# A change to a kernel

A Trainium2 kernel in raw Bass. Each change is traced through the code before it is run; then its result is given, and at the end why.

## The inputs

From the reference program:

~~~python
D_MODEL = 1024
BATCH = 1
SEQ = 256
DEPTH = 2
MEM_LEN = 256
Q_BLOCK = 128
RMS_EPS = 1e-6
SSM_WIDTH = D_MODEL // 2
SSM_GROUP = 16
SSM_GROUPS = SSM_WIDTH // SSM_GROUP
SSM_STATE = 64
SB_HEADS = 8
SB_HEAD_DIM = 64
SB_WIDTH = SB_HEADS * SB_HEAD_DIM
DA_HEADS = 4
DA_QK_DIM = 64
DA_V_DIM = 2 * DA_QK_DIM
DA_QK_WIDTH = DA_HEADS * 2 * DA_QK_DIM
DA_WIDTH = DA_HEADS * DA_V_DIM
ROT_DIM = DA_QK_DIM // 4
ROPE_THETA = 500000.0
N_BRANCH = 3
BRANCH_WIDTH = 512
XA_HEADS = 4
XA_HEAD_DIM = 128
XA_WIDTH = XA_HEADS * XA_HEAD_DIM
MLP_HIDDEN = 4 * D_MODEL
IN_SPLITS = (SSM_WIDTH, SB_WIDTH, SB_WIDTH, SB_WIDTH, DA_QK_WIDTH, DA_QK_WIDTH, DA_WIDTH, N_BRANCH * D_MODEL)
N_IN = sum(IN_SPLITS)
kernel_name = 'hybrid_s5_stickbreak_diffattn_gated'
~~~

The reference program's inputs, by name, type and shape:

~~~text
x: float32 [1, 256, 1024]
mem: float32 [1, 256, 1024]
positions: int32 [1, 256]
norm_mix: float32 [2, 1024]
w_in: float32 [2, 1024, 6656]
ssm_lam_re: float32 [2, 32, 64]
ssm_lam_im: float32 [2, 32, 64]
ssm_log_dt: float32 [2, 32]
ssm_b_re: float32 [2, 32, 64, 16]
ssm_b_im: float32 [2, 32, 64, 16]
ssm_c_re: float32 [2, 32, 16, 64]
ssm_c_im: float32 [2, 32, 16, 64]
ssm_d: float32 [2, 512]
ssm_w_glu: float32 [2, 512, 1024]
diff_lambda: float32 [2, 4, 64]
diff_subln: float32 [2, 128]
w_branch: float32 [2, 3, 512, 1024]
w_out: float32 [2, 1024, 1024]
norm_cross: float32 [2, 1024]
norm_mem: float32 [2, 1024]
w_xq: float32 [2, 1024, 512]
w_xkv: float32 [2, 1024, 1024]
w_xo: float32 [2, 512, 1024]
norm_mlp: float32 [2, 1024]
w_up: float32 [2, 1024, 4096]
w_down: float32 [2, 4096, 1024]
norm_final: float32 [1024]
~~~

## The kernel

This version passes the check below. Parts that the changes do not touch are left out, as marked.

~~~python
import math
from contextlib import ExitStack
import numpy as np
import concourse.bass as bass
from concourse import mybir
ALU = mybir.AluOpType
ACT = mybir.ActivationFunctionType
AX = mybir.AxisListType
F32 = mybir.dt.float32
F32R = mybir.dt.float32r
I32 = mybir.dt.int32
P = 128
DEPTH, D, T = 2, 1024, 256
NT = T // P
KD = D // P
BW = 512
KB = BW // P
HIDDEN = 4 * D
SB_PAIRS, HD = 4, 64
DA_HEADS = 4
XA_HEADS = 4
ROT, ROT_HALF = 16, 8
ROPE_THETA = 500000.0
RMS_EPS = 1e-6
GROUPS, GC, STATES = 32, 16, 64
STILES = GROUPS * STATES // P
BL = 4
NB = T // BL
PC = BL * GC
TAB_STEPS = 6
HALVES = [slice(0, PC), slice(PC, 2 * PC)]
X_PARTS = [slice(0, 2), slice(2, 4), slice(4, 8)]
BIG, NEG = 3.0e38, -1.0e30
TWO_PI = 2 * math.pi
PI_HI = float(np.float32(6.28125))
PI_MID = float(np.float32(TWO_PI - 6.28125))
PI_LO = float(np.float32(TWO_PI - 6.28125 - float(np.float32(TWO_PI - 6.28125))))
PI_SAFE = float(np.nextafter(np.float32(math.pi), np.float32(0)))
ROUND = 1.5 * 2.0 ** 23
CW = 1024
LO, HI = 7, 4
AHEAD = HI // 2
R_MIX, R_CROSS, R_MEM, R_MLP, R_D, R_SUBLN, R_LRE, R_LIM, R_DT, R_END = 0, 8, 16, 24, 32, 48, 49, 65, 96, 112
def plan():
    units, name = [], {}
    def add(key, *u):
        name[key] = len(units)
        units.append(u)
    def wide(key, mat, kind, c0, n=2):
        for i in range(n):
            if kind == "T":
                add((key, i), mat, "T", KD, 256, 0, c0 + 256 * i)
            else:
                add((key, i), mat, "N", 4, 512, 4 * (i % 2), c0 + 512 * (i // 2))
# ... lines 55 to 74 left out
    def up(g):
        for i in range(2):
            add(("up", g, i), "w_up", "T", KD, 256, 0, 512 * g + 256 * i)
    def down(g):
        for cb in range(2):
            add(("down", g, cb), "w_down", "N", 4, 512, 4 * g, 512 * cb)
    groups = HIDDEN // 512
    up(0)
    for g in range(1, groups):
        up(g)
        down(g - 1)
    down(groups - 1)
    return units, name
UNITS, AT_UNIT = plan()
NU = len(UNITS)
NC = 2 * NU
FIRST = [13, 12]
K_AT = [22, 25]
F_AT = [15, 18, 2 * (AT_UNIT["up", 0, 0] + 13) + 11, 2 * (AT_UNIT["up", 0, 0] + 13) + 14]
MIDWAY = []
def side_stages(l):
    side = {u: [] for u in range(-1, NU)}
    def after(u, *stage):
        side[u].append(stage)
    up0 = AT_UNIT["up", 0, 0]
    if l:
        after(-1, "turn_x", "mix", 0)
        after(-1, "mm_k", 1)
        after(-1, "turn_x", "mix", 1)
    after(-1, "norm", "mix")
    if l == 0:
# ... lines 106 to 109 left out
    for half in range(2):
# ... lines 111 to 118 left out
    def pre(tgt, u):
        after(u["ct"], "p_ct", tgt)
        for r in range(2):
            after(u["cv"][r], "p_cv", tgt, r)
        after(u["b0"], "p_b0", tgt)
        after(u["f"][0], "mm_f", tgt)
        after(u["f"][1], "p_f", tgt)
        for n in range(3):
            after(u["bt"][n], "p_bt", tgt, n)
        for at, k, part in u["ph"]:
            after(at, "p_ph", tgt, k, part)
# ... lines 130 to 197 left out
RANK = {"da_o": -1, "da_t": 1, "sb_p": 0, "da_p": 0, "sb_u": 1, "sb_s": 2, "da_s": 2, "da_c": 3, "da_n": 3,
        "ssm_in": 4, "ssm_out": 6}
SIDES = [side_stages(l) for l in range(DEPTH)]
ACT_PREP_EARLY = set(range(0, 16)) | set(range(AT_UNIT["up", 0, 0], NU))
DVE_PREP_EARLY = set(range(0, 6)) | set(range(AT_UNIT["up", 0, 0], NU))
ACT_EVAC_LAST = set(range(17, 23))
PREP_BEFORE_EVAC = set(range(AT_UNIT["up", 0, 0], NU))
# ... lines 205 to 222 left out
def opens(key):
    if key[0] in ("sv", "dq", "dk", "dv", "xv"):
        return key[1] == 0
    if key[0] == "wout":
        return key[1] % 2 == 0
    if key[0] == "down":
        return key[1] == 0
    return True
def closes(key):
    if key[0] in ("sv", "dq", "dk", "dv", "xv"):
        return key[1] == 1
    if key[0] == "wout":
        return key[1] % 2 == 1
    if key[0] == "down":
        return key[1] == HIDDEN // 512 - 1
    return True
TURN_BANKS = ["X0", "X1", "A2", "A3"]
# ... lines 240 to 254 left out
NORMS = ["mix", "cross", "mlp"]
NORM_SEQ = [(l, n) for l in range(DEPTH) for n in ("mix", "mem", "cross", "mlp") if n != "mem" or l == 0]
KEYS = [None] * NU
for _k, _i in AT_UNIT.items():
    KEYS[_i] = _k
BANKS = ["A0", "A1", "A2", "A3", "T0", "T1", "X0", "X1"]
USES = {b: [] for b in BANKS}
# ... lines 262 to 269 left out
OWN_SIGNAL = ("ssm_out", "sb_p", "da_p")
FULLS = {b: [k for k in USES[b] if not (k[1] in AT_UNIT or k[1] == ("down",) or k[1][0] in OWN_SIGNAL)] for b in BANKS}
class Signal:
    def __init__(self, ctx, nc, name, per_layer, credit=0, step=1, total=None):
        self.sem = ctx.enter_context(nc.semaphore(name))
        self.name, self.per_layer, self.credit, self.step, self.made = name, per_layer, credit, step, 0
        self.total = per_layer * DEPTH if total is None else total
    def value(self, layer, n):
        return layer * (self.per_layer * self.step) + (n * self.step + self.credit)
class Steps:
    def __init__(self, order, layer=None):
        self.order, self.n, self.last, self.layer = order, 0, None, layer
    def mid(self):
        self.n += 1
        self.last = (self.order, self.n)
        return self.order, 1
    def sig(self, signal, n=None):
        signal.made += 1
        n = signal.made - self.layer * signal.per_layer if n is None else n
        self.last = (signal.sem, signal.value(self.layer, n))
        return signal.sem, 1
    def mark(self, milestones):
        milestones.n += 1
        self.last = (milestones.order, milestones.n)
        return milestones.order, 1
    def at(self, signal, n):
        return signal.sem, signal.value(self.layer, n)
    def mine(self):
        return self.last
def hybrid_trunk(nc, a, out):
    with ExitStack() as ctx:
        def sb(name, shape, dt=F32):
            return ctx.enter_context(nc.sbuf_tensor("s_" + name, shape, dt))
        def sem(name):
            return ctx.enter_context(nc.semaphore(name))
        def signal(name, per_layer, credit=0, step=1, total=None):
            s = Signal(ctx, nc, name, per_layer, credit, step, total)
            signals.append(s)
            return s
        def counted(name, total, credit=0, step=1):
            return signal(name, 0, credit, step, total)
# ... lines 311 to 321 left out
        uB = sb("uB", [P, STILES, NB])
# ... lines 323 to 346 left out
        eps = sb("eps", [P, 2])
# ... lines 348 to 354 left out
        xn = gates[:, 0:8, :].rearrange("p (t k) n -> p t (k n)", t=NT)
# ... lines 356 to 368 left out
        uB_flat = uB[:, :, :].rearrange("p i n -> p (i n)")
# ... lines 370 to 376 left out
        def merged(cb):
            return (bT_hi[:, 0:4, :], bT_lo[:, 0:4, :]) if cb == 0 else (hT_hi[:, 4:8, :], hT_lo[:, 4:8, :])
        def macc(cb, j):
            return dv[:, j, :] if cb == 0 else st_y[:, 0, 512 * j:512 * j + 512]
# ... lines 381 to 383 left out
        bank = {b: ctx.enter_context(nc.psum_tensor("p_" + b, [P, 512], F32)) for b in BANKS}
# ... lines 385 to 391 left out
        half_rows = signal("half_rows", len(by_rows))
# ... lines 393 to 427 left out
        NJ = NT * DA_HEADS
# ... lines 429 to 435 left out
        mem_hi, mem_lo = signal("mem_hi", KD // 2), signal("mem_lo", KD // 2)
        xmax_ready, xw_ready = signal("xmax_ready", XA_HEADS), signal("xw_ready", XA_HEADS)
        xo_hi = signal("xo_hi", XA_HEADS)
        NUP = 2 * (HIDDEN // 512)
        up_copied = signal("up_copied", NUP)
        sq_made, hid_hi, hid_ready = signal("sq_made", NUP), signal("hid_hi", NUP), signal("hid_ready", NUP)
        act_order, dve_order, pool_order = sem("act_order"), sem("dve_order"), sem("pool_order")
        pos_landed = sem("pos_landed")
        sp_held = sem("sp_held")
        nf_landed, stored = sem("nf_landed"), sem("stored")
        consts_made, zeroed = sem("consts_made"), sem("zeroed")
        pre_act, pre_dve = sem("pre_act"), sem("pre_dve")
        end_act, end_dve = sem("end_act"), sem("end_dve")
        def full_at(l, b, stage):
            return full[b], FULLS[b].index((l, stage)) + 1
        def before(l, b, use):
            return free[b], USES[b].index((l, use))
        def freed(l, b, use):
            return free[b], USES[b].index((l, use)) + 1
        def chunk_src(g):
            l, c = divmod(g, NC)
            return a["weights"][l, c].rearrange("p (k n) -> p k n", k=UNITS[c // 2][2] // 2)
        def wslot(tile, u):
            return tile.rearrange("p (k n) -> p k n", k=UNITS[u][2] // 2)
        def f32(ap):
            return ap.bitcast(F32)
        gain_row = {"mix": R_MIX, "cross": R_CROSS, "mlp": R_MLP}
        SS, R0, VV, TT, RSTD = (stat[:, 2 * i:2 * i + 2] for i in range(5))
        SS1, SS0V, RMEM = stat[:, 36:38], stat[:, 38:40], stat[:, 64:66]
        dg = [ptmp[:, t * P:t * P + P] for t in range(NT)]
        DNB = [stat[:, 10 + 2 * i:12 + 2 * i] for i in range(2)]
        DMX = stat[:, 14:16]
        DRS = [stat[:, 16 + 2 * i:18 + 2 * i] for i in range(2)]
        DRR, DR2 = stat[:, 20:22], stat[:, 22:23]
        XRS = [stat[:, 24 + 2 * i:26 + 2 * i] for i in range(XA_HEADS)]
        XNB = [stat[:, 32 + 2 * i:34 + 2 * i] for i in range(XA_HEADS)]
        OSS, OR0, OVV, OTT, ORSTD = (stat[:, 40 + 4 * i:44 + 4 * i] for i in range(5))
        GSUB = stat[:, 60:61]
        XSCALE, DSCALE = float(P) ** -0.5, float(HD) ** -0.5
        DT, LD, DEC4, T1, T2 = (small[:, i, :] for i in range(5))
        RDEN, DECAY = DT, LD
        LB1, PART = small[:, 6:8, :], small[:, 8:12, :].rearrange("p (r n) i -> p r n i", r=2)
        TH, THR, COS, SIN = (small[:, i:i + 8, :] for i in (12, 20, 28, 36))
        THA, KK = TH, SIN
        TURN = small[:, 28:44, :].rearrange("p (r n) i -> p r n i", r=2)
        FACTORS = small[:, 44:60, :].rearrange("p (r n) i -> p r n i", r=2)
        RC, RS, RN, R2 = (stat[:, i:i + 2] for i in (66, 68, 70, 72))
        def norm_input(l, which, half, t):
            if which == "mem":
                return rows_landed, 1
            if which == "mix" and l == 0:
                return x_landed, 1
            if which == "mix":
                b = f"A{2 * half + t}"
                return free[b], sum(k[0] < l for k in USES[b])
            if which == "cross":
                return freed(l, f"A{2 * half + t}", ("wout", 2 * half))
            return freed(l, f"A{2 * (1 - half) + t}", ("xo", half))
        def angles(t):
            return 1 + TAB_STEPS + (t == 0)
        def by_place(ap):
            return ap.rearrange("p (k b j) -> p k j b", b=NB, j=BL)
        def by_tile(ap):
            return ap.rearrange("p (k n) -> p k n", n=T)
        def by_block(ap):
            return ap.rearrange("p (k j b) -> p k j b", b=NB, j=BL)
        def rows_done(u, t):
            return (chunk_done, 2 * u + 2) if t else (half_rows, by_rows.index(u) + 1)
        def x_part(t, key):
            cb = {"wout": lambda: key[1] // 2, "xo": lambda: key[1], "down": lambda: key[2]}[key[0]]()
            return x[:, t, 512 * cb:512 * cb + 512]
        def coming(l, u):
            if u < 0:
                return list(range(AHEAD)) if l == 0 else []
            n = l * NU + u + AHEAD
            return [n] if n < DEPTH * NU else []
        u_turn = nc.dram_tensor("u_turn", (DEPTH, BW, T), F32, kind="Internal").ap()
        k_turn = nc.dram_tensor("k_turn", (DEPTH, 2 * GC, STILES, PC), F32, kind="Internal").ap()
        f_turn = nc.dram_tensor("f_turn", (DEPTH, BL, 2, 2 * STILES, STATES), F32, kind="Internal").ap()
        y_turn = nc.dram_tensor("y_turn", (DEPTH, BW, T), F32, kind="Internal").ap()
        block = ctx.enter_context(nc.Block())
        @block.sync
        def _(sp):
            def load_chunk(g):
                if g >= LO:
                    sp.wait_ge(chunk_done.sem, g - LO + 1)
                sp.dma_start(wslot(raw[g % LO][:, :], g % NC // 2), chunk_src(g)).then_inc(raw_landed[g % LO], 16)
            def load(dst, src, landed):
                landed.made += 1
                sp.dma_start(dst, src).then_inc(landed.sem, 16)
            def load_params(t):
                load(col[:, :], a["col"][t], prm_landed)
            def load_matrices(t):
                load(dv[:, :, :], a["ssm_bc"][t], mat_landed)
            def load_b(t):
                load(bt[:, :, :, :], a["ssm_bt"][t], bt_landed)
            def turn_f(t, part, st):
                if part == 0:
                    sp.wait_ge(*st.at(*freed(0, "X0", ("mm_f", t))))
                    for r in range(2):
                        for h in range(2):
                            load(f_turn[t, :, h, STILES * r:STILES * r + STILES, :], fT[PC * r:PC * r + PC, PC * h:PC * h + PC],
                                 f_out)
                else:
                    sp.wait_ge(*st.at(f_out, 4 * (t + 1)))
                    for h in range(2):
                        for j in range(BL):
# ... lines 543 to 545 left out
            def spread_k(l, part, st):
                if part == 0:
                    use = ("mm_k", l)
                    sp.wait_ge(*st.at(*freed(l, stage_banks(use)[0], use)))
                    dst = k_turn[l].rearrange("p (m q) n -> q p m n", q=4)
                    for q in range(4):
                        load(dst[q], kst[32 * q:32 * q + 32, :, :], k_out)
                else:
                    sp.wait_ge(*st.at(k_out, 4))
                    for h in range(2):
                        for j in range(BL):
                            p = PC * h + GC * j
                            load(kt[p:p + GC, :, GC * j:PC], k_turn[l][GC * h:GC * h + GC, :, 0:PC - GC * j], k_in)
            def load_x_t(i):
                k = X_PARTS[i]
                load(x_t[:, k, :], a["x_t"][:, k, :], xt_landed[i])
            def turn_u(l, part, st):
                if part < 2:
                    sp.wait_ge(*st.at(*freed(l, ["A0", "A2"][part], ("u", part))))
                    load(u_turn[l].rearrange("(k p) n -> p k n", p=P)[:, 2 * part:2 * part + 2, :],
                         u_flat[:, 512 * part:512 * part + 512].rearrange("p (k n) -> p k n", n=T), u_out)
                else:
                    sp.wait_ge(*st.at(u_out, 2))
                    src = u_turn[l].rearrange("(i h c) (j b) -> h j c i b", h=2, c=GC, j=BL)
                    for h in range(2):
                        for j in range(BL):
                            p = PC * h + GC * j
                            load(uB[p:p + GC, :, :], src[h, j], u_in)
            def turn_y(l, part, st):
                if part == 0:
                    for i, b in enumerate(("A2", "A0")):
                        sp.wait_ge(*st.at(*freed(l, b, ("ssm_out", 2 * i))))
                    dst = y_turn[l].rearrange("(i h c) (j b) -> h j c i b", h=2, c=GC, j=BL)
                    for h in range(2):
                        for j in range(BL):
                            p = PC * h + GC * j
                            load(dst[h, j], y_flat[p:p + GC, :].rearrange("c (i b) -> c i b", b=NB), y_out)
                else:
                    sp.wait_ge(*st.at(y_out, 2 * BL))
                    load(gl, y_turn[l].rearrange("(k p) n -> p k n", p=P), y_in)
            for l in range(DEPTH):
                st = Steps(None, l)
                for c in range(NC):
# ... lines 589 to 602 left out
                    if l == 0 and c == 2 * AT_UNIT["up", 1, 0]:
                        sp.wait_ge(*st.at(prm_read, 1))
                        sp.wait_ge(*st.at(*freed(l, "A3", ("turn_x", "mlp", 1))))
                        load_params(1)
                    if l == 0 and c == 2 * AT_UNIT["up", 1, 1]:
# ... lines 608 to 615 left out
                        turn_u(l, (16, 17, 24).index(c), st)
                    if c in (2 * (FIRST[l] + 6) + 9, 2 * (FIRST[l] + 6) + 12):
                        turn_y(l, int(c == 2 * (FIRST[l] + 6) + 12), st)
                    if l == 0 and c == 2 * AT_UNIT[("gate", 0), 0]:
                        sp.wait_ge(*st.at(s_ready, KB))
                        load(mem_raw, a["mem"][0].rearrange("(t p) d -> p t d", p=P), rows_landed)
                        sp.wait_ge(*st.at(lam_made, 1))
                        load(mem_t[:, :, :], a["mem_t"], mem_landed)
            sp.wait_ge(chunk_done.sem, chunk_done.value(DEPTH - 1, 2 * AT_UNIT["up", 2, 0]))
            sp.dma_start(uB_flat, a["norm_final"].partition_broadcast(P))\
              .then_inc(nf_landed, 16)
            for t in range(NT):
                sp.wait_ge(end_dve, 7 + t)
                sp.dma_start(out[0].rearrange("(t p) d -> p t d", p=P)[:, t, :], xn[:, t, :]).then_inc(stored, 16)
            sp.wait_ge(stored, 16 * NT)
        @block.gpsimd
        def _(pool):
            for s in signals:
                if s.credit:
                    pool.sem_inc(s.sem, s.credit)
            nc.gpsimd.memset(kt[:, :, :], 0.0).then_inc(zeroed, 1)
            nc.gpsimd.memset(bN0[:, :, :, :], 0.0).then_inc(zeroed, 1)
            cst = Steps(consts_made)
            nc.gpsimd.memset(ident[:, :], 0.0).then_inc(*cst.mid())
            nc.gpsimd.memset(tri[:, :], 1.0).then_inc(*cst.mid())
# ... lines 641 to 656 left out
            def tt(o, i0, i1, op=ALU.mult):
                return nc.gpsimd.tensor_tensor(o, i0, i1, op)
# ... lines 659 to 665 left out
                def pair(m):
                    return m.unsqueeze(1).broadcast_to([P, 2, STILES])
# ... lines 668 to 680 left out
                def product(o, f, g):
                    tt(o, f, g[:, 0:1, :, :].broadcast_to([P, 2, 2, STILES])).then_inc(*st.mid())
                    tt(PART, f, g[:, 1:2, :, :].broadcast_to([P, 2, 2, STILES])).then_inc(*st.mid())
                    pool.wait_ge(*st.mine())
                    tt(o[:, 0], o[:, 0], PART[:, 1], ALU.subtract).then_inc(*st.mid())
                    ins = tt(o[:, 1], o[:, 1], PART[:, 0], ALU.add)
                    return ins
                def factor(i, n=1, step=1):
                    return FACTORS[:, :, i:i + step * (n - 1) + 1:step, :]
# ... lines 690 to 745 left out
        def _(act):
            def fn(o, i, f=ACT.Copy, **kw):
                return nc.scalar.activation(o, i, f, **kw)
            act.dma_start(x_t[:, X_PARTS[0], :], a["x_t"][:, X_PARTS[0], :]).then_inc(xt_landed[0].sem, 16)
            act.dma_start(col[:, :], a["col"][0]).then_inc(prm_landed.sem, 16)
            act.dma_start(stat[:, 62:64].bitcast(I32), a["positions"]).then_inc(pos_landed, 16)
            xt_landed[0].made += 1
            prm_landed.made += 1
            act.wait_ge(pre_dve, 1)
            for l in range(DEPTH):
# ... lines 756 to 758 left out
                def prep_chunk(g):
                    act.wait_ge(raw_landed[g % LO], 16 * (g // LO + 1))
                    if g >= HI:
                        act.wait_ge(chunk_done.sem, g - HI + 1)
                    fn(w_hi[g % HI][:, :], raw[g % LO][:, :]).then_inc(*st.sig(hi_made, g + 1 - l * NC))
                def prep(u):
                    prep_chunk(2 * u)
                    prep_chunk(2 * u + 1)
                def stats(which, half):
# ... lines 768 to 778 left out
                    if half == 0:
                        fn(SS0V, SS, ACT.Identity, scale=1.0 / D, bias=eps[:, 0:1]).then_inc(*st.mid())
                    else:
                        for t in range(NT):
                            fn(R0[:, t:t + 1], SS1[:, t:t + 1], ACT.Ln, scale=1.0 / D, bias=SS0V[:, t:t + 1])\
                                .then_inc(*st.mid())
                        act.wait_ge(*st.mine())
                        fn(R0, R0, ACT.Exp, scale=-0.5).then_inc(*st.sig(norm_r0))
                def norm(which):
                    if which == "mix" and l:
# ... lines 789 to 800 left out
                    for j, b in enumerate(TURN_BANKS):
                        act.wait_ge(*st.at(*full_at(l, b, ("turn_x", which, j // 2))))
                        for k in (0, 1):
                            fn(hT_hi[:, 2 * j + k, :], bank[b][:, k * T:k * T + T], ACT.Identity,
                               scale=col[:, g + 2 * j + k:g + 2 * j + k + 1]).then_inc(*st.sig(norm_hi))
                def p_dt(t):
                    act.wait_ge(*st.at(prm_landed, t + 1))
                    fn(DT, col[:, R_DT:R_DT + 16], ACT.Exp).then_inc(*st.sig(dt_ready))
                def p_angle(t):
                    act.wait_ge(*st.at(lam_dt, t + 1))
                    fn(DEC4, LD, ACT.Exp, scale=float(BL)).then_inc(*st.mid())
                    act.wait_ge(*st.mine())
                    fn(DECAY, LD, ACT.Exp).then_inc(*st.sig(decay_ready))
                    act.preload_act_table_set("trig_and_small")
                def p_cos(t):
                    act.wait_ge(*st.at(angle_ready, t + 1))
                    n = angles(t)
                    fn(THA[:, 0:n, :], THR[:, 0:n, :], ACT.Abs).then_inc(*st.mid())
                    fn(SIN[:, 0:n, :], THR[:, 0:n, :], ACT.Sin).then_inc(*st.mid())
                    act.wait_ge(*st.mine())
                    fn(COS[:, 0:n, :], THA[:, 0:n, :], ACT.Sin, scale=-1.0, bias=eps[:, 1:2]).then_inc(*st.sig(cs_ready))
                    act.preload_act_table_set("natural_log_exp_and_others")
                def p_f(t):
                    act.wait_ge(*st.at(*full_at(l, "X0", ("mm_f", t))))
                    fn(fT[:, :], bank["X0"][:, 0:P]).then_inc(*st.sig(*freed(l, "X0", ("mm_f", t))))
                def gated(n):
                    for i, bk in ((2, "T0"), (3, "T1")):
                        act.wait_ge(*st.at(*freed(l, bk, (("gate", n), i))))
# ... lines 829 to 834 left out
                    def take(o, bk, use, f=ACT.Copy, done=(chunk_done, 2 * u + 2), **kw):
                        act.wait_ge(*st.at(*done))
                        fn(o, bank[bk][:, :], f, **kw).then_inc(*st.sig(*freed(l, bk, use)))
                    def flat(o):
                        return o.rearrange("p k n -> p (k n)")
# ... lines 840 to 889 left out
                def stage(s):
# ... lines 891 to 924 left out
                    elif kind == "da_o":
                        qt = s[1]
                        act.wait_ge(*st.at(*full_at(l, "X1", s)))
                        fn(bT_hi[:, 8:12, qt * P:qt * P + P], bank["X1"][:, :].rearrange("p (h n) -> p h n", n=P),
                                  ACT.Identity, scale=GSUB).then_inc(*st.sig(da_hi))
                    elif kind == "mem_split":
                        j = s[1]
# ... lines 932 to 960 left out
                def later(s):
                    kind = s[0]
                    if kind == "sb_s":
                        z = z_b[s[1] % 2]
                        act.wait_ge(*st.at(*freed(l, "X0", s)))
                        act.wait_ge(*st.at(*freed(l, "X1", s)))
                        fn(nl, z, ACT.Abs).then_inc(*st.mid())
                        act.wait_ge(*st.mine())
                        fn(nl, nl, ACT.Exp, scale=-1.0).then_inc(*st.mid())
                        act.wait_ge(*st.mine())
                        fn(nl, nl, ACT.Ln, bias=1.0).then_inc(*st.sig(ln_ready))
                    elif kind == "da_s":
                        j = s[1]
                        nk = P * (j // DA_HEADS + 1)
                        act.wait_ge(*st.at(dmax_ready, j + 1))
                        for c in range(2):
                            ins = fn(p_b[j % 2][:, c, 0:nk], p_b[j % 2][:, c, 0:nk], ACT.Exp, scale=DSCALE,
                                     bias=DNB[j % 2][:, c:c + 1], accum_out=DRS[j % 2][:, c:c + 1])
                            ins.then_inc(*st.sig(dexp_ready)) if c else ins.then_inc(*st.mid())
                    elif kind == "da_n":
                        qt = s[1]
                        act.wait_ge(*st.at(oss_ready, qt + 1))
                        fn(OR0, OSS, ACT.Ln, scale=1.0 / P, bias=eps[:, 0:1]).then_inc(*st.mid())
                        act.wait_ge(*st.mine())
                        fn(OR0, OR0, ACT.Exp, scale=-0.5).then_inc(*st.sig(o_r0))
                    elif kind == "gelu":
                        for i, b in enumerate(("A2", "A0")):
                            act.wait_ge(*st.at(y_done, 2 * i + 2))
                            fn(y_flat[:, 512 * i:512 * i + 512], bank[b][:, :], ACT.Gelu_apprx_tanh)\
                                .then_inc(*st.sig(*freed(l, b, ("ssm_out", 2 * i))))
                        act.preload_act_table_set("natural_log_exp_and_others")
                    elif kind == "gelu_split":
                        act.wait_ge(*st.at(y_in, 1))
                        for i in range(2):
                            fn(bT_hi[:, 2 * i:2 * i + 2, :], gl[:, 2 * i:2 * i + 2, :]).then_inc(*st.sig(gelu_hi))
                for u in range(-1, NU):
                    nxt = coming(l, u)
                    if u >= 0 and u not in PREP_BEFORE_EVAC | ACT_EVAC_LAST:
# ... lines 999 to 1012 left out
                        evac(u)
                    for n in nxt[n_first:]:
                        prep(n)
                    for s in SIDES[l][u]:
                        act.wait_ge(*st.mine())
                        later(s)
                act.wait_ge(*st.mine())
            for half in range(2):
                for t in range(NT):
                    b = f"A{2 * half + t}"
                    act.wait_ge(free[b].sem, free[b].value(0, free[b].total))
                    if half:
                        act.wait_ge(end_act, 1 + t)
                    c = slice(512 * half, 512 * half + 512)
                    fn(squares[t], x[:, t, c], ACT.Square, accum_out=(SS1 if half else SS)[:, t:t + 1])\
                        .then_inc(end_act, 1)
            act.wait_ge(end_act, 4)
            fn(SS0V, SS, ACT.Identity, scale=1.0 / D, bias=eps[:, 0:1]).then_inc(end_act, 1)
            act.wait_ge(end_act, 5)
            for t in range(NT):
                fn(R0[:, t:t + 1], SS1[:, t:t + 1], ACT.Ln, scale=1.0 / D, bias=SS0V[:, t:t + 1]).then_inc(end_act, 1)
            act.wait_ge(end_act, 7)
            fn(R0, R0, ACT.Exp, scale=-0.5).then_inc(end_act, 1)
        @block.vector
        def _(dve):
            V = nc.vector
            def newton(c, r0, ss, n, v, t, r):
                V.tensor_scalar(v, ss, 1.0 / n, RMS_EPS, ALU.mult, ALU.add).then_inc(*c.mid())
                V.tensor_tensor(t, r0, r0, ALU.mult).then_inc(*c.mid())
                dve.wait_ge(*c.mine())
                V.tensor_tensor(t, t, v, ALU.mult).then_inc(*c.mid())
                dve.wait_ge(*c.mine())
                V.tensor_scalar(t, t, -0.5, 1.5, ALU.mult, ALU.add).then_inc(*c.mid())
                dve.wait_ge(*c.mine())
                V.tensor_tensor(r, r0, t, ALU.mult).then_inc(*c.mid())
                dve.wait_ge(*c.mine())
            def reduce_angle(c, th, k, o):
                V.tensor_scalar(k, th, 1.0 / TWO_PI, ROUND, ALU.mult, ALU.add).then_inc(*c.mid())
                dve.wait_ge(*c.mine())
                V.tensor_scalar(k, k, ROUND, None, ALU.subtract).then_inc(*c.mid())
                dve.wait_ge(*c.mine())
                V.scalar_tensor_tensor(out=o, in0=k, scalar=-PI_HI, in1=th, op0=ALU.mult, op1=ALU.add)\
                 .then_inc(*c.mid())
                dve.wait_ge(*c.mine())
                V.scalar_tensor_tensor(out=o, in0=k, scalar=-PI_MID, in1=o, op0=ALU.mult, op1=ALU.add)\
                 .then_inc(*c.mid())
                dve.wait_ge(*c.mine())
                V.scalar_tensor_tensor(out=o, in0=k, scalar=-PI_LO, in1=o, op0=ALU.mult, op1=ALU.add)\
                 .then_inc(*c.mid())
                dve.wait_ge(*c.mine())
            pst, mst = Steps(dve_order), Steps(pre_dve)
            V.memset(eps[:, 0:1], RMS_EPS).then_inc(*pst.mid())
            V.memset(eps[:, 1:2], math.pi / 2).then_inc(*pst.mark(mst))
            dve.wait_ge(*pst.mine())
            for l in range(DEPTH):
                st = Steps(dve_order, l)
                dve.sem_clear(dve_order)
                def tt(o, i0, i1, op=ALU.mult):
                    return V.tensor_tensor(o, i0, i1, op)
                def flat(o):
                    return o.rearrange("p k n -> p (k n)")
                def rope_angles():
                    dve.wait_ge(pos_landed, 16)
                    V.tensor_copy(stat[:, 10:12], stat[:, 62:64].bitcast(I32)).then_inc(*st.mid())
                    dve.wait_ge(*st.mine())
                    power = -np.arange(0, ROT, 2, dtype=np.float32) / np.float32(ROT)
                    inv = (np.float32(ROPE_THETA) ** power).astype(np.float32)
                    ang = TH[:, 7, :].rearrange("p (t j) -> p t j", t=NT)
                    for j in range(ROT_HALF):
                        V.tensor_scalar(ang[:, :, j], stat[:, 10:12], float(inv[j]), None, ALU.mult).then_inc(*st.mid())
                def lambdas(kind):
                    if kind == "lam_sum":
# ... lines 1085 to 1092 left out
                    for i in range(DEPTH):
# ... lines 1094 to 1096 left out
                        dve.wait_ge(*st.mine())
                        V.tensor_scalar(lam_all[:, 0, i:i + 1], lam_all[:, 0, i:i + 1], init, None, ALU.subtract)\
                            .then_inc(*st.mid())
                        V.memset(lam_all[:, 1, i:i + 1], 1.0 - init).then_inc(*(st.mid() if i == 0 else st.sig(lam_made)))
                def prep_chunk(g):
                    dve.wait_ge(hi_made.sem, g + 1)
                    tt(w_lo[g % LO][:, :], raw[g % LO][:, :], f32(w_hi[g % HI][:, :]), ALU.subtract)\
                        .then_inc(*st.sig(lo_made, g + 1 - l * NC))
                def prep(u):
                    prep_chunk(2 * u)
                    prep_chunk(2 * u + 1)
                def p_params(t):
                    dve.wait_ge(*st.at(prm_landed, t + 1))
                    V.tensor_copy(lam[:, :], lam_all[:, :, t:t + 1].rearrange("p a b -> p (a b)")).then_inc(*st.mid())
                    dve.wait_ge(*st.mine())
                    tt(GSUB, col[:, R_SUBLN:R_SUBLN + 1], lam[:, 1:2]).then_inc(*st.sig(prm_read))
                def stats(which):
# ... lines 1114 to 1122 left out
                    dve.wait_ge(*st.mine())
                    V.tensor_scalar(TT, TT, -0.5, 1.5, ALU.mult, ALU.add).then_inc(*st.mid())
                    dve.wait_ge(*st.mine())
                    if which in ("mem", "mix"):
                        tt(RMEM if which == "mem" else RC, R0, TT).then_inc(*st.mid())
                    if which == "mix":
                        if l == 0:
# ... lines 1130 to 1138 left out
                    if which == "mlp":
                        tt(R2, R0, TT).then_inc(*st.mid())
                        dve.wait_ge(*st.mine())
                        tt(R2, R2, R2).then_inc(*st.mid())
                def row():
                    dve.wait_ge(*st.at(*full_at(l, "A1", ("row",))))
                    V.tensor_copy(r_row[:, :], bank["A1"][:, 0:T]).then_inc(*st.sig(*freed(l, "A1", ("row",))))
                    dve.wait_ge(*st.mine())
                def put_u():
                    dve.wait_ge(*st.at(chunk_done, 2 * AT_UNIT["u", 1] + 2))
                    for i, bk in enumerate(("A0", "A2")):
                        tt(by_block(u_flat[:, 512 * i:512 * i + 512]), by_place(bank[bk][:, :]),
                           by_place(r_row[:, :]).broadcast_to([P, 2, BL, NB])).then_inc(*st.sig(*freed(l, bk, ("u", i))))
# ... lines 1152 to 1174 left out
                def p_angle(t):
                    dve.wait_ge(*st.at(sum_ready, t + 1))
                    V.reciprocal(RDEN, T1).then_inc(*st.sig(den_ready))
                def p_cos(t):
                    n = angles(t)
                    dve.wait_ge(*st.at(theta_ready, t + 1))
                    reduce_angle(st, TH[:, 0:n, :], KK[:, 0:n, :], THR[:, 0:n, :])
                    V.tensor_scalar(THR[:, 0:n, :], THR[:, 0:n, :], PI_SAFE, -PI_SAFE, ALU.min, ALU.max)\
                     .then_inc(*st.sig(angle_ready))
                def products(raw, r, f, n, o):
                    q = [o[:, 1024 * i:1024 * i + n * STILES * GC].rearrange("p (n i c) -> p n i c", n=n, c=GC) for i in range(2)]
                    for i, m in enumerate((r, 1 - r)):
                        tt(q[i], raw[:, m, :, :].unsqueeze(1).broadcast_to([P, n, STILES, GC]),
                           FACTORS[:, i, f:f + n, :].unsqueeze(3).broadcast_to([P, n, STILES, GC])).then_inc(*st.mid())
                    dve.wait_ge(*st.mine())
                    return q
                def early(t):
                    return att[:, 0:2048] if t == 0 else qk[:, :, :].rearrange("p k n -> p (k n)")
                def p_ct(t):
                    dve.wait_ge(*st.at(mat_landed, t + 1))
                    V.tensor_scalar(c_raw[:, 1, :, :], c_raw[:, 1, :, :], -1.0, None, ALU.mult).then_inc(*st.mid())
                    dve.wait_ge(*st.mine())
                    for r in range(2):
                        V.tensor_copy(ct[:, r, :, 0:GC], c_raw[:, r, :, :]).then_inc(*(st.sig(ct0_ready) if r else st.mid()))
                def p_cv(t, r):
                    dve.wait_ge(*st.at(pow_ready, t + 1))
                    q = products(c_raw, r, 0, BL - 1, early(t))
                    tt(ct[:, r, :, GC:PC].rearrange("p i (n c) -> p n i c", c=GC), q[0], q[1],
                       ALU.subtract if r else ALU.add).then_inc(*st.sig(ct_ready))
# ... lines 1204 to 1217 left out
                def p_k(t):
                    use = ("mm_k", t)
                    b = stage_banks(use)[0]
                    src = bank[b][:, 0:BL * PC].rearrange("p (m c) -> p m c", c=PC)
                    dve.wait_ge(*st.at(*full_at(l, b, use)))
                    V.tensor_copy(kst[:, :, GC:PC], src[:, :, GC:PC]).then_inc(*st.mid())
                    tt(kst[:, :, 0:GC], src[:, :, 0:GC], diag_d, ALU.add).then_inc(*st.sig(*freed(l, b, use)))
                def p_bt(t, n):
                    if n == 0:
                        dve.wait_ge(*st.at(bt_landed, t + 1))
                        dve.wait_ge(*st.at(f_in, 2 * BL * (t + 1)))
                        for i in range(2):
                            tt(st_y[:, i, :], bT[:, i], bF[:, i]).then_inc(*st.mid())
                    elif n == 1:
                        for i in range(2):
                            tt(bF[:, 1 - i], bT[:, i], bF[:, 1 - i]).then_inc(*st.mid())
                    else:
                        tt(bT[:, 0], st_y[:, 0, :], st_y[:, 1, :], ALU.subtract).then_inc(*st.mid())
                        tt(bT[:, 1], bF[:, 0], bF[:, 1], ALU.add).then_inc(*st.sig(bt_ready))
# ... lines 1237 to 1264 left out
                    def turned(r):
                        return phase[:, r, sl, 1:NB].unsqueeze(1).broadcast_to([P, 2, 4, NB - 1])
# ... lines 1267 to 1284 left out
                    def back(r):
                        return phase[:, r, sl, :].unsqueeze(1).broadcast_to([P, 2, 4, NB])
# ... lines 1287 to 1291 left out
                def residual(key, banks):
                    for t, b in enumerate(banks):
                        dve.wait_ge(*st.at(*rows_done(AT_UNIT[key], t)))
                        use = ("down",) if key[0] == "down" else ("wout", key[1] - 1) if key[0] == "wout" else key
                        if key[0] == "down":
                            ins = V.scalar_tensor_tensor(out=x_part(t, key), in0=bank[b][:, :], scalar=R2[:, t:t + 1],
                                                         in1=x_part(t, key), op0=ALU.mult, op1=ALU.add)
                        else:
                            ins = tt(x_part(t, key), x_part(t, key), bank[b][:, :], ALU.add)
                        ins.then_inc(*st.sig(*freed(l, b, use)))
                def evac(u):
# ... lines 1303 to 1307 left out
                    def take(o, bk, use):
                        dve.wait_ge(*st.at(chunk_done, 2 * u + 2))
                        V.tensor_copy(o, bank[bk][:, :]).then_inc(*st.sig(*freed(l, bk, use)))
                    def scaled(o, scale=1.0):
                        dve.wait_ge(*st.at(chunk_done, 2 * u + 2))
                        V.scalar_tensor_tensor(out=o, in0=bank[b[0]][:, :].rearrange("p (k n) -> p k n", n=T), scalar=scale,
                                               in1=r_row[:, :].unsqueeze(1).broadcast_to([P, 2, T]),
                                               op0=ALU.mult, op1=ALU.mult).then_inc(*st.sig(*freed(l, b[0], key)))
# ... lines 1316 to 1384 left out
                def stage(s):
# ... lines 1386 to 1436 left out
                    elif kind == "da_s":
# ... lines 1438 to 1449 left out
                        dve.wait_ge(*st.mine())
                        V.tensor_scalar(DNB[j % 2], DMX, -DSCALE, None, ALU.mult).then_inc(*st.sig(dmax_ready))
                    elif kind == "da_c":
                        qt = s[1]
# ... lines 1454 to 1494 left out
                def later(s):
                    kind = s[0]
                    if kind == "sb_s":
                        z = z_b[s[1] % 2]
                        dve.wait_ge(*st.at(ln_ready, s[1] + 1))
                        V.scalar_tensor_tensor(out=nl, in0=z, scalar=0.0, in1=nl, op0=ALU.max, op1=ALU.add)\
                         .then_inc(*st.sig(nl_ready))
                    elif kind == "da_s":
                        j = s[1]
                        nk = P * (j // DA_HEADS + 1)
                        p = p_b[j % 2]
                        dve.wait_ge(*st.at(dexp_ready, j + 1))
                        V.reciprocal(DRR, DRS[j % 2]).then_inc(*st.mid())
                        dve.wait_ge(*st.mine())
                        tt(DR2, DRR[:, 1:2], lam[:, 0:1]).then_inc(*st.mid())
                        V.tensor_scalar(p[:, 0, 0:nk], p[:, 0, 0:nk], DRR[:, 0:1], None, ALU.mult).then_inc(*st.mid())
                        dve.wait_ge(*st.mine())
                        V.scalar_tensor_tensor(out=p[:, 0, 0:nk], in0=p[:, 1, 0:nk], scalar=DR2,
                                                      in1=p[:, 0, 0:nk], op0=ALU.mult, op1=ALU.add)\
                                                          .then_inc(*st.sig(dw_ready))
                    elif kind == "p_cv":
                        p_cv(*s[1:])
                    elif kind == "p_bt":
                        p_bt(*s[1:])
                    elif kind == "p_ph":
                        p_ph(*s[1:])
                    elif kind == "p_b0":
                        p_b0(s[1])
                    elif kind == "ssm_in":
                        ssm_in(s[1])
                    elif kind == "da_n":
                        qt = s[1]
                        o4 = o_b.rearrange("p (h n) -> p h n", n=P)
                        sq4 = att[:, 0:512].rearrange("p (h n) -> p h n", n=P)
                        tt(sq4, o4, o4).then_inc(*st.mid())
                        dve.wait_ge(*st.mine())
                        V.tensor_reduce(OSS, sq4, AX.X, ALU.add).then_inc(*st.sig(oss_ready))
                        dve.wait_ge(*st.at(o_r0, qt + 1))
                        newton(st, OR0, OSS, P, OVV, OTT, ORSTD)
                        tt(o4, o4, ORSTD.unsqueeze(2).broadcast_to([P, 4, P])).then_inc(*st.sig(on_ready))
                    elif kind == "gelu_split":
                        for i in range(2):
                            dve.wait_ge(*st.at(gelu_hi, i + 1))
                            tt(bT_lo[:, 2 * i:2 * i + 2, :], gl[:, 2 * i:2 * i + 2, :], f32(bT_hi[:, 2 * i:2 * i + 2, :]),
                               ALU.subtract).then_inc(*st.sig(gelu_ready))
                for u in range(-1, NU):
                    nxt = coming(l, u)
                    if u >= 0 and u not in PREP_BEFORE_EVAC:
                        evac(u)
                    n_first = len(nxt) if u in DVE_PREP_EARLY else 0
                    for n in nxt[:n_first]:
                        prep(n)
                    if u in PREP_BEFORE_EVAC:
                        evac(u)
                    for s in SIDES[l][u]:
                        if s in (("p_angle", 0), ("p_ct", 0)):
                            prep_chunk(2 + (s[0] == "p_ct"))
                            n_first = AHEAD
                        if st.last:
                            dve.wait_ge(*st.mine())
                        stage(s)
                    scores = [s for s in SIDES[l][u] if s[0] == "da_s"]
                    for n in nxt[n_first:]:
                        prep_chunk(2 * n)
                        for s in scores:
                            dve.wait_ge(*st.mine())
                            later(s)
                        prep_chunk(2 * n + 1)
                    for s in SIDES[l][u]:
                        if s not in scores:
                            dve.wait_ge(*st.mine())
                            later(s)
                dve.wait_ge(*st.mine())
            est = Steps(end_dve)
            dve.wait_ge(nf_landed, 16)
            for t in range(NT):
                V.tensor_tensor(xn[:, t, :], x[:, t, :], uB[:, :, :].rearrange("p i n -> p (i n)"), ALU.mult)\
                 .then_inc(*est.mid())
            dve.wait_ge(end_act, 8)
            V.scalar_tensor_tensor(out=VV, in0=SS1, scalar=1.0 / D, in1=SS0V, op0=ALU.mult, op1=ALU.add)\
             .then_inc(*est.mid())
            dve.wait_ge(*est.mine())
            for t in range(NT):
                V.scalar_tensor_tensor(out=TT[:, t:t + 1], in0=R0[:, t:t + 1], scalar=R0[:, t:t + 1],
                                       in1=VV[:, t:t + 1], op0=ALU.mult, op1=ALU.mult).then_inc(*est.mid())
            dve.wait_ge(*est.mine())
            V.tensor_scalar(TT, TT, -0.5, 1.5, ALU.mult, ALU.add).then_inc(*est.mid())
            dve.wait_ge(*est.mine())
            for t in range(NT):
                V.tensor_scalar(xn[:, t, :], xn[:, t, :], R0[:, t:t + 1], TT[:, t:t + 1], ALU.mult, ALU.mult)\
                 .then_inc(*est.mid())
        @block.tensor
        def _(pe):
            mm = nc.tensor.matmul
            def turn(o, i, n=P):
                return nc.tensor.transpose(o, i, ident[0:n, 0:n])
            pe.wait_ge(consts_made, 8)
            def turn_rows(b, j, src):
                for k in (0, 1):
                    for t in range(NT):
                        c = (2 * j + k) * P
                        ins = turn(bank[b][:, k * T + t * P:k * T + t * P + P], src[:, t, c:c + P])
                return ins
            for l in range(DEPTH):
                st = Steps(None, l)
                def three(o, lhi, llo, rhi, rlo, first, last, **kw):
                    mm(o, lhi, rhi, start=first, stop=False, **kw)
                    mm(o, lhi, rlo, start=False, stop=False, **kw)
                    return mm(o, llo, rhi, start=False, stop=last, **kw)
# ... lines 1604 to 1638 left out
                def unit(u, late):
# ... lines 1640 to 1645 left out
                    for half in range(2):
                        g = l * NC + 2 * u + half
                        for w in inputs(key, half):
                            pe.wait_ge(*st.at(*w))
                        pe.wait_ge(hi_made.sem, g + 1)
                        pe.wait_ge(lo_made.sem, g + 1)
                        wh, wl = wslot(w_hi[g % HI][:, :], u), wslot(w_lo[g % LO][:, :], u)
                        if kind == "T":
# ... lines 1654 to 1888 left out
_INS = ["x", "x_t", "mem", "mem_t", "positions", "col", "ssm_bc", "ssm_bt", "weights", "diff_lambda", "norm_final"]
def _columns(i):
    col = np.zeros((DEPTH, P, R_END), np.float32)
    for r, name, n in ((R_MIX, "norm_mix", KD), (R_CROSS, "norm_cross", KD), (R_MEM, "norm_mem", KD),
                       (R_MLP, "norm_mlp", KD), (R_SUBLN, "diff_subln", 1)):
        col[:, :, r:r + n] = i[name].reshape(DEPTH, n, P).transpose(0, 2, 1)
    skip = i["ssm_d"].reshape(DEPTH, BL, 4, 2, GC).transpose(0, 2, 3, 4, 1)
    col[:, :, R_D:R_D + BL] = skip.reshape(DEPTH, P, BL)
    for r, name in ((R_LRE, "ssm_lam_re"), (R_LIM, "ssm_lam_im")):
        col[:, :, r:r + STILES] = i[name].reshape(DEPTH, STILES, P).transpose(0, 2, 1)
    col[:, :, R_DT:R_DT + STILES] = i["ssm_log_dt"].reshape(DEPTH, STILES, 2).transpose(0, 2, 1).repeat(STATES, axis=1)
    return col
def _matrices(i):
    b = [i[n].reshape(DEPTH, STILES, 2, STATES, GC).transpose(0, 2, 3, 1, 4) for n in ("ssm_b_re", "ssm_b_im")]
    c = [i[n].reshape(DEPTH, STILES, 2, GC, STATES).transpose(0, 2, 4, 1, 3) for n in ("ssm_c_re", "ssm_c_im")]
    return np.stack([m.reshape(DEPTH, P, STILES * GC) for m in b + c], axis=2).reshape(DEPTH, P, NT, BW)
def _by_place(i):
    b = np.stack([i[n].reshape(DEPTH, STILES, 2, STATES, GC) for n in ("ssm_b_re", "ssm_b_im")], axis=1)
    b = b.transpose(0, 3, 5, 1, 2, 4)[:, :, None].repeat(BL, axis=2)
    return b.reshape(DEPTH, P, 2, STILES, STATES)
def _chunks(i):
    out = np.empty((DEPTH, NC, P, CW), np.float32)
    for l in range(DEPTH):
        for c in range(NC):
            mat, kind, kt, cols, k0, c0 = UNITS[c // 2]
            m = i[mat[0]][l, mat[1]] if isinstance(mat, tuple) else i[mat][l]
            n, k0 = kt // 2, k0 + kt // 2 * (c % 2)
            out[l, c] = m[k0 * P:(k0 + n) * P, c0:c0 + cols].reshape(n, P, cols).transpose(1, 0, 2).reshape(P, CW)
    return out
def _turned(m):
    return m[0].T.reshape(KD, P, T).transpose(1, 0, 2)
def kernel(**inputs):
# ... lines 1921 to 1930 left out
    for name in _INS:
        v = _np.ascontiguousarray(laid[name])
        arrays[f"in_{name}"] = v
        args[name] = nc.dram_tensor(f"in_{name}", v.shape, mybir.dt.from_np(v.dtype), kind="ExternalInput").ap()
    out = nc.dram_tensor("out_0", (1, T, D), F32, kind="ExternalOutput").ap()
# ... lines 1936 to 1939 left out
~~~

## The check

Each version is built for the chip and then run in the instruction-level simulator with its race detector on. The run must end, and the outputs must be finite and agree with the reference within bounds. A version can fail by a data race, a semaphore race, a deadlock, NaN or inf, wrong values, a read of memory that it has not written, or a refusal by the build. The simulator fills memory that was never written with NaN and refuses most reads of bytes that still belong to an earlier tile. The race detector takes semaphore waits and drains, with what follows from them, as order. Queue order serves between TensorE's matmuls and transposes, except in the row-tile case below; on another engine it does not order a compute instruction's write after an earlier compute instruction's read, whatever the distance. It also counts as data races, when nothing orders them, two engines on one PSUM bank and 32-partition quadrant, reads included; two matmuls from different row tiles of one tiling mode into one bank and quadrant; and two Pool instructions in which different Q7 cores both read or both write the same 16 partitions, the cores being counted from each operand's start partition. A wait on an engine's compute instruction covers its earlier compute instructions. Most reads of SBUF or PSUM bytes last written under another tensor's name are refused, padding included.

## Change 1, to the kernel above

~~~diff
--- before.py
+++ after.py
@@ -90,6 +90,7 @@
 NC = 2 * NU
 FIRST = [13, 12]
 K_AT = [22, 25]
+END = 640
 F_AT = [15, 18, 2 * (AT_UNIT["up", 0, 0] + 13) + 11, 2 * (AT_UNIT["up", 0, 0] + 13) + 14]
 MIDWAY = []
 def side_stages(l):
@@ -445,7 +446,7 @@
         nf_landed, stored = sem("nf_landed"), sem("stored")
         consts_made, zeroed = sem("consts_made"), sem("zeroed")
         pre_act, pre_dve = sem("pre_act"), sem("pre_dve")
-        end_act, end_dve = sem("end_act"), sem("end_dve")
+        end_act, end_dve, end_scaled = sem("end_act"), sem("end_dve"), sem("end_scaled")
         def full_at(l, b, stage):
             return full[b], FULLS[b].index((l, stage)) + 1
         def before(l, b, use):
@@ -625,7 +626,8 @@
             sp.dma_start(uB_flat, a["norm_final"].partition_broadcast(P))\
               .then_inc(nf_landed, 16)
             for t in range(NT):
-                sp.wait_ge(end_dve, 7 + t)
+                sp.wait_ge(end_dve, 10 + t)
+                sp.wait_ge(end_scaled, 1 + t)
                 sp.dma_start(out[0].rearrange("(t p) d -> p t d", p=P)[:, t, :], xn[:, t, :]).then_inc(stored, 16)
             sp.wait_ge(stored, 16 * NT)
         @block.gpsimd
@@ -1022,17 +1024,21 @@
                     b = f"A{2 * half + t}"
                     act.wait_ge(free[b].sem, free[b].value(0, free[b].total))
                     if half:
-                        act.wait_ge(end_act, 1 + t)
+                        act.wait_ge(end_act, 3)
                     c = slice(512 * half, 512 * half + 512)
                     fn(squares[t], x[:, t, c], ACT.Square, accum_out=(SS1 if half else SS)[:, t:t + 1])\
                         .then_inc(end_act, 1)
-            act.wait_ge(end_act, 4)
-            fn(SS0V, SS, ACT.Identity, scale=1.0 / D, bias=eps[:, 0:1]).then_inc(end_act, 1)
-            act.wait_ge(end_act, 5)
-            for t in range(NT):
-                fn(R0[:, t:t + 1], SS1[:, t:t + 1], ACT.Ln, scale=1.0 / D, bias=SS0V[:, t:t + 1]).then_inc(end_act, 1)
+                    if half:
+                        act.wait_ge(end_act, 4 + 2 * t)
+                        fn(R0[:, t:t + 1], SS1[:, t:t + 1], ACT.Ln, scale=1.0 / D, bias=SS0V[:, t:t + 1]).then_inc(end_act, 1)
+                if half == 0:
+                    act.wait_ge(end_act, 2)
+                    fn(SS0V, SS, ACT.Identity, scale=1.0 / D, bias=eps[:, 0:1]).then_inc(end_act, 1)
             act.wait_ge(end_act, 7)
             fn(R0, R0, ACT.Exp, scale=-0.5).then_inc(end_act, 1)
+            act.wait_ge(end_dve, 9)
+            for t in range(NT):
+                fn(xn[:, t, END:], xn[:, t, END:], ACT.Identity, scale=RC[:, t:t + 1]).then_inc(end_scaled, 1)
         @block.vector
         def _(dve):
             V = nc.vector
@@ -1064,6 +1070,11 @@
             V.memset(eps[:, 0:1], RMS_EPS).then_inc(*pst.mid())
             V.memset(eps[:, 1:2], math.pi / 2).then_inc(*pst.mark(mst))
             dve.wait_ge(*pst.mine())
+            est = Steps(end_dve)
+            def gained(half):
+                c = slice(512 * half, 512 * half + 512)
+                for t in range(NT):
+                    V.tensor_tensor(xn[:, t, c], x[:, t, c], uB_flat[:, c], ALU.mult).then_inc(*est.mid())
             for l in range(DEPTH):
                 st = Steps(dve_order, l)
                 dve.sem_clear(dve_order)
@@ -1539,6 +1550,10 @@
                                ALU.subtract).then_inc(*st.sig(gelu_ready))
                 for u in range(-1, NU):
                     nxt = coming(l, u)
+                    if l + 1 == DEPTH and u + 1 == NU:
+                        dve.wait_ge(nf_landed, 16)
+                        dve.wait_ge(*st.mine())
+                        gained(0)
                     if u >= 0 and u not in PREP_BEFORE_EVAC:
                         evac(u)
                     n_first = len(nxt) if u in DVE_PREP_EARLY else 0
@@ -1565,11 +1580,7 @@
                             dve.wait_ge(*st.mine())
                             later(s)
                 dve.wait_ge(*st.mine())
-            est = Steps(end_dve)
-            dve.wait_ge(nf_landed, 16)
-            for t in range(NT):
-                V.tensor_tensor(xn[:, t, :], x[:, t, :], uB[:, :, :].rearrange("p i n -> p (i n)"), ALU.mult)\
-                 .then_inc(*est.mid())
+            gained(1)
             dve.wait_ge(end_act, 8)
             V.scalar_tensor_tensor(out=VV, in0=SS1, scalar=1.0 / D, in1=SS0V, op0=ALU.mult, op1=ALU.add)\
              .then_inc(*est.mid())
@@ -1580,9 +1591,10 @@
             dve.wait_ge(*est.mine())
             V.tensor_scalar(TT, TT, -0.5, 1.5, ALU.mult, ALU.add).then_inc(*est.mid())
             dve.wait_ge(*est.mine())
+            V.tensor_tensor(RC, R0, TT, ALU.mult).then_inc(*est.mid())
+            dve.wait_ge(*est.mine())
             for t in range(NT):
-                V.tensor_scalar(xn[:, t, :], xn[:, t, :], R0[:, t:t + 1], TT[:, t:t + 1], ALU.mult, ALU.mult)\
-                 .then_inc(*est.mid())
+                V.tensor_scalar(xn[:, t, 0:END], xn[:, t, 0:END], RC[:, t:t + 1], None, ALU.mult).then_inc(*est.mid())
         @block.tensor
         def _(pe):
             mm = nc.tensor.matmul
~~~

### Trace

1. The hunks, in order.
- `END = 640`: a new module constant, a column split of `xn`.
- `end_scaled`: one new semaphore.
- SP: the store of row tile t waits `end_dve` at 10 + t and `end_scaled` at 1 + t, formerly `end_dve` at 7 + t.
- ACT tail: `SS0V` moves after half 0 and each `Ln` follows its half-1 Square. Two in-place Identity writes over `xn[:, t, 640:]` are added, scaled by `RC`, after `end_dve` 9.
- DVE: `est` moves up and `gained(half)` is defined.
- DVE loop: at layer 1, u = NU-1, it waits for `nf_landed` and `st.mine()`, then runs `gained(0)`.
- DVE tail: the full-width products become `gained(1)`.
- DVE tail: `RC = R0 * TT` is added, and the last scaling covers columns 0:640 by `RC` only.

2. ACT counts on `end_act`. Half 0: the Squares for t=0 and t=1 give 1 and 2. The wait is for 2, and `SS0V` gives 3. Half 1, t=0: wait 3, Square gives 4, wait `4 + 2 * 0` = 4, Ln gives 5. For t=1: wait 3 (already met), Square gives 6, wait `4 + 2 * 1` = 6, Ln gives 7. Wait 7, then Exp gives 8. DVE waits `end_act, 8`, so the total matches. Only ACT increments this semaphore.

3. Does any removed ACT wait leave a hazard? The old `1 + t` protected the reuse of `squares[t]`; 3 covers both half-0 Squares. `SS0V` reads both columns of `SS` after 2. Ln at t reads `SS1[:, t]` after its own Square has completed, and `SS0V` at 3 was waited for before that. Exp rewrites both columns of `R0` after 7. Each read-after-write on ACT therefore has a semaphore.

4. Is the earlier write of `SS0V` or of `R0[:, 0:1]` safe against DVE's older reads in the layer's mlp statistics? Half 0 waits `free[b].value(0, free[b].total)` for A0 and A1, and `residual` on DVE signals those at the end of the first column half. A wait on that increment covers earlier DVE instructions, and `R2`, formed from these statistics, is an operand of that residual. The reads lie behind the wait.

5. DVE counts on `end_dve`. `gained(0)`: 1, 2. `gained(1)`: 3, 4. `VV`: 5. The two `TT` columns: 6, 7. The `TT` affine: 8. `RC`: 9. The scalings: 10, 11. ACT waits 9, and SP waits 10 and 11. ACT's Identities give `end_scaled` 1 and 2, and SP waits for those. `dve.sem_clear(dve_order)` names another semaphore. Every count agrees.

6. Does `gained(0)` read finished `x`? `plan` ends with `down(groups - 1)`, whose loop adds cb=0 and then cb=1, so unit NU-2 is ("down", 7, 0) and NU-1 is ("down", 7, 1). `x_part` maps cb=0 to columns 0:512. The body of `evac` is partly left out; `closes` is true for key[1] = 7, and DVE is where `residual` lives. Iteration NU-2 runs `evac` under `PREP_BEFORE_EVAC`, before iteration NU-1 starts. `nxt` is empty there, since n = NU + NU - 2 + 2 = 2·NU is not below 2·NU. The new `dve.wait_ge(*st.mine())` waits on the latest DVE increment, which covers the residual. The residual of NU-1 then writes only 512:1024, which `gained(0)` never touches. The read is ordered.

7. Can the `nf_landed` wait, now before the last evacuation, hang? SP issues that DMA after all chunk loads and after `chunk_done` of unit ("up", 2, 0) in layer 1. The last chunk load, g = 2·NC - 1, waits for `chunk_done` at g - 7 + 1, that is for a chunk about seven back, in unit NU-4. DVE has made every low part and evacuated through NU-2 by then. Nothing SP needs lies behind DVE's wait, so there is no cycle.

8. Is `xn` free while PE still computes the last unit? `xn[:, t, 0:512]` is `gates[:, 4t:4t+2, :]`: tiles 0, 1, 4 and 5. Formerly these writes followed the last residual, hence the end of all matmuls; now they may overlap the matmuls of ("down", 7, 1). The question is whether those matmuls read `gates`. Where hidden activations are stored is in left-out lines. The printed lines keep split matmul operands in `hT_hi/lo`, `bT_hi/lo` and the like, and show no matmul operand in `gates`. If a temporary of the up units sits there, its readers precede `hid_ready`, which the matmuls of ("down", 7, 0) presumably needed before the residual already waited for. No printed line shows a conflict; this is the residual uncertainty.

9. Does ACT's Square scratch overlap `xn`? Before the change, DVE's full `xn` products and ACT's half-0 and half-1 Squares had no wait between them, and the race detector accepted that. Since detection goes by ordering, `squares` must lie apart from all of `xn`, in both row tiles. The earlier start therefore brings no collision with them.

10. The scaling. ACT reads and writes columns 640:1024, DVE columns 0:640; both follow `RC` at 9, and that also covers `gained(1)` at 3 and 4. DVE itself waits `est.mine()` after `RC`. The two engines share no bytes. `RC` is `stat[:, 66:68]`, written by DVE in both rows' columns under the same tensor. Its older readers served the cross norm of layer 1 and lie far behind the final residual through the engine chains.

11. Operand legality. The Trainium skill states that ACTIVATE computes func(scale·in + bias) with scale as an immediate or a per-partition pointer; `scale=RC[:, t:t + 1]` is that, as `scale=GSUB` is. `gained` multiplies [P, 512] by `uB_flat[:, c]` of [P, 512], both starting at partition 0. The norm weight was loaded through `uB_flat`, the same tensor's view, and nothing rewrites it. `gained(1)` needs no second `nf_landed` wait, since the same queue waited before.

12. Values. Old: xn·R0·TT. New: xn·(R0·TT), equal up to rounding. All 1024 columns are multiplied by the gain (512 + 512) and scaled (640 + 384) exactly once. One more semaphore is a small growth; the full count cannot be formed here.

13. Weighing. Counts, hazards and coverage close on printed lines. The riskiest new access is `gained(0)` writing part of `gates` while the last unit's matmuls run. Its reads are closed by `dve.wait_ge(*st.mine())`, and its writes are safe provided the hidden operands are not in `gates`, which nothing printed contradicts. The version is expected to pass; the alternative would be a data race there.

Verdict before the run: it passes the check (chance of passing: 85 in 100).

### Result

The version passed the check. It also gave the right result on a Trainium2 chip.

## Why change 1 passed

A near version failed with a data race:

~~~text
RaceCondition: Single-core race (core 0)
READ(s_x) without proper synchronization with prior op WRITE(s_x) which is DVE instruction #1171, but this READ is only synchronized with DVE instructions through #1168.
Prior Instruction I-5915 : DVE TensorScalarPtr wait:S[half_rows]>=21 out=[dt.float32@s_x_set:[[2048, 128], [1, 512]]] in=[dt.float32@p_A0_set:[[512, 128], [1, 512]], dt.float32@s_stat_set+72:[[74, 128], [1, 1]], dt.float32@s_x_set:[[2048, 128], [1, 512]]] op0=AluOpType.mult reverse0=False op1=AluOpType.add reverse1=False apply_transpose=False is_tensor_scalar_addr=False is_scalar_tensor_tensor=True is_tensor_tensor_scan=False negate_second_output=False  update:S[A0_free]++1
[cut]
~~~

From that version to this one:

~~~diff
--- before.py
+++ after.py
@@ -1553,4 +1553,5 @@
                     if l + 1 == DEPTH and u + 1 == NU:
                         dve.wait_ge(nf_landed, 16)
+                        dve.wait_ge(*st.mine())
                         gained(0)
                     if u >= 0 and u not in PREP_BEFORE_EVAC:
~~~

The easiest place to break was the early read of `x`. `gained(0)` moved the first half of the gain products from after the whole layer loop to just before the last unit's evacuation, so it reads columns 0:512 of `x` right after DVE's own `residual` of ("down", 7, 0) wrote them. DVE queue order does not order that read. The line `dve.wait_ge(*st.mine())` before `gained(0)` does: it waits on DVE's latest layer increment, which covers the earlier residuals.

The near version differs only by that line, and its run reports the pair's writer. I-5915 writes `s_x` for 512 columns with no printed offset, reads `p_A0`, and scales by `s_stat_set+72`, which is `R2[:, 0:1]`. That is the `down` arm of `residual` for row tile 0, cb = 0. It is DVE instruction #1171, while the read is ordered only through #1168. The reader is not named; likely it is the first `tensor_tensor` of `gained(0)`.

The rule comes from the check and the message. The Trainium skill agrees that the VectorE drain does not make a same-engine read after a write safe; it also measured one intervening op as enough. The near version on a chip: not run.

`gained(1)` keeps the older `dve.wait_ge(*st.mine())` that ends each layer.

The trace in hindsight. Step 6 decided it: it found the writer, unit ("down", 7, 0), and closed the read with the wait whose removal fails.

Step 7 is loose in "after `chunk_done` of unit ("up", 2, 0)", as a reading of SP's own wait before that DMA. The count is `2 * AT_UNIT["up", 2, 0]`, while a finished unit u is `2 * u + 2`, so that wait itself asks only for the units before it, through ("down", 0, 1); the last chunk load has already waited for a later one. The absence of a cycle stands.

Step 8 rested on left-out lines ("presumably needed"); the pass settles, for the simulator, that the early write into `gates` meets no unordered access. Step 10's "served the cross norm of layer 1" is a guess: the printed write of `RC` is in the `mix` branch, and its older readers are left out. Step 9 inferred the place of `squares` from the earlier pass.

To carry over. When a read on VectorE is moved earlier, up behind the same engine's write of those bytes, check that a semaphore wait covering that write moves with it, since the checker does not take queue order there.
